# A change to a kernel

A Trainium2 kernel in Tile. Each change is traced through the code before it is run; then its result is given, and at the end why.

## The reference

~~~python
import jax, jax.numpy as jnp
from jax import lax
import numpy as np
D_MODEL = 1024
BATCH = 1
SEQ = 512
DEPTH = 1
N_HEADS = 8
HEAD_DIM = 64
D_ATT = N_HEADS * HEAD_DIM
IDX_HEADS = 8
IDX_DIM = 32
TOPK_MAX = 256
Q_BLOCK = 128
D_RNN = 1024
RNN_BLOCKS = 16
RNN_BW = D_RNN // RNN_BLOCKS
CONV_W = 4
LRU_C = 8.0
D_FF = 2816
EPS = 1e-6
SPLITS = (D_ATT, HEAD_DIM, HEAD_DIM, IDX_HEADS * IDX_DIM, IDX_DIM, IDX_HEADS,
          D_RNN, D_RNN, D_MODEL, D_MODEL)
N_IN = sum(SPLITS)
kernel_name = "hybrid_dsa_rglru_macaron"
def rmsnorm(x, g):
    x32 = x.astype(jnp.float32)
    y = x32 * lax.rsqrt(jnp.mean(x32 * x32, axis=-1, keepdims=True) + EPS)
    return (y * g.astype(jnp.float32)).astype(x.dtype)
def swiglu(x, w_gate, w_up, w_down):
    return (jax.nn.silu(x @ w_gate) * (x @ w_up)) @ w_down
def split_columns(z):
    offsets = [int(o) for o in np.cumsum(SPLITS)[:-1]]
    return jnp.split(z, offsets, axis=-1)
def causal_dwconv(x, w, b):
    c = x.shape[-1]
    y = lax.conv_general_dilated(
        x, w[:, None, :], window_strides=(1,), padding=[(CONV_W - 1, 0)],
        dimension_numbers=("NWC", "WIO", "NWC"), feature_group_count=c)
    return y + b
def block_diag_linear(x, w, b):
    bsz, s, _ = x.shape
    xb = x.reshape(bsz, s, RNN_BLOCKS, RNN_BW)
    return jnp.einsum("bsni,nij->bsnj", xb, w).reshape(bsz, s, D_RNN) + b
def rg_lru(x, w_a, b_a, w_x, b_x, lam):
    r = jax.nn.sigmoid(block_diag_linear(x, w_a, b_a).astype(jnp.float32))
    i = jax.nn.sigmoid(block_diag_linear(x, w_x, b_x).astype(jnp.float32))
    log_a = -LRU_C * r * jax.nn.softplus(-lam.astype(jnp.float32))
    a = jnp.exp(log_a)
    u = jnp.sqrt(-jnp.expm1(2.0 * log_a)) * i * x.astype(jnp.float32)
    def combine(left, right):
        a1, b1 = left
        a2, b2 = right
        return a1 * a2, a2 * b1 + b2
    _, h = lax.associative_scan(combine, (a, u), axis=1)
    return h.astype(x.dtype)
def dsa_attention(q, k, v, qi, ki, wi):
    bsz, s = k.shape[0], k.shape[1]
    topk = min(TOPK_MAX, s // 4)
    nb = s // Q_BLOCK
    key_pos = jnp.arange(s)
    def to_blocks(t):
        return jnp.moveaxis(t.reshape((bsz, nb, Q_BLOCK) + t.shape[2:]), 1, 0)
    def one_block(args):
        q_b, qi_b, wi_b, start = args
        q_pos = start + jnp.arange(Q_BLOCK)
        causal = key_pos[None, :] <= q_pos[:, None]
        logits = jnp.einsum("bqhd,bsd->bqhs", qi_b.astype(jnp.float32),
                            ki.astype(jnp.float32)) * (IDX_DIM ** -0.5)
        score = jnp.einsum("bqhs,bqh->bqs", jax.nn.relu(logits), wi_b.astype(jnp.float32))
        score = jnp.where(causal[None], score, -jnp.inf)
        _, idx = lax.top_k(score, topk)
        valid = idx <= q_pos[None, :, None]
        k_sel = jax.vmap(lambda kk, ii: kk[ii])(k, idx)
        v_sel = jax.vmap(lambda vv, ii: vv[ii])(v, idx)
        sc = jnp.einsum("bqhd,bqkd->bqhk", q_b, k_sel).astype(jnp.float32) * (HEAD_DIM ** -0.5)
        sc = jnp.where(valid[:, :, None, :], sc, -jnp.inf)
        p = jax.nn.softmax(sc, axis=-1)
        return jnp.einsum("bqhk,bqkd->bqhd", p.astype(v.dtype), v_sel)
    starts = jnp.arange(nb) * Q_BLOCK
    out = lax.map(one_block, (to_blocks(q), to_blocks(qi), to_blocks(wi), starts))
    return jnp.moveaxis(out, 0, 1).reshape(bsz, s, N_HEADS * HEAD_DIM)
def hybrid_mixer(h, w_in, conv_w, conv_b, rg_wa, rg_ba, rg_wx, rg_bx, rg_lam,
                 w_att_proj, w_rnn_proj, w_out):
    bsz, s, _ = h.shape
    z = h @ w_in
    q, k, v, qi, ki, wi, xr, gr, ga_logit, gr_logit = split_columns(z)
    att = dsa_attention(q.reshape(bsz, s, N_HEADS, HEAD_DIM), k, v,
                        qi.reshape(bsz, s, IDX_HEADS, IDX_DIM), ki,
                        wi * (IDX_HEADS ** -0.5))
    xr = causal_dwconv(xr, conv_w, conv_b)
    rnn = rg_lru(xr, rg_wa, rg_ba, rg_wx, rg_bx, rg_lam) * jax.nn.gelu(gr)
    merged = (jax.nn.sigmoid(ga_logit) * (att @ w_att_proj)
              + jax.nn.sigmoid(gr_logit) * (rnn @ w_rnn_proj))
    return merged @ w_out
def setup_inputs(seed: int = 0) -> dict:
    key = jax.random.key(seed)
    ks = jax.random.split(key, 24)
    f32 = jnp.float32
    def w(k, shape, fan_in):
        return jax.random.normal(k, shape, f32) * (fan_in ** -0.5)
    def gain(k, shape):
        return 1.0 + 0.01 * jax.random.normal(k, shape, f32)
    u = jax.random.uniform(ks[13], (DEPTH, D_RNN), f32, minval=0.9, maxval=0.999)
    a0 = u ** (1.0 / LRU_C)
    lam = jnp.log(a0) - jnp.log1p(-a0)
    return {
        "x": jax.random.normal(ks[0], (BATCH, SEQ, D_MODEL), f32),
        "ffn1_norm": gain(ks[1], (DEPTH, D_MODEL)),
        "ffn1_wg": w(ks[2], (DEPTH, D_MODEL, D_FF), D_MODEL),
        "ffn1_wu": w(ks[3], (DEPTH, D_MODEL, D_FF), D_MODEL),
        "ffn1_wd": w(ks[4], (DEPTH, D_FF, D_MODEL), D_FF),
        "mix_norm": gain(ks[5], (DEPTH, D_MODEL)),
        "w_in": w(ks[6], (DEPTH, D_MODEL, N_IN), D_MODEL),
        "conv_w": w(ks[7], (DEPTH, CONV_W, D_RNN), CONV_W),
        "conv_b": 0.01 * jax.random.normal(ks[8], (DEPTH, D_RNN), f32),
        "rg_wa": w(ks[9], (DEPTH, RNN_BLOCKS, RNN_BW, RNN_BW), RNN_BW),
        "rg_ba": 0.01 * jax.random.normal(ks[10], (DEPTH, D_RNN), f32),
        "rg_wx": w(ks[11], (DEPTH, RNN_BLOCKS, RNN_BW, RNN_BW), RNN_BW),
        "rg_bx": 0.01 * jax.random.normal(ks[12], (DEPTH, D_RNN), f32),
        "rg_lam": lam,
        "w_att_proj": w(ks[14], (DEPTH, D_ATT, D_MODEL), D_ATT),
        "w_rnn_proj": w(ks[15], (DEPTH, D_RNN, D_MODEL), D_RNN),
        "w_out": w(ks[16], (DEPTH, D_MODEL, D_MODEL), D_MODEL),
        "ffn2_norm": gain(ks[17], (DEPTH, D_MODEL)),
        "ffn2_wg": w(ks[18], (DEPTH, D_MODEL, D_FF), D_MODEL),
        "ffn2_wu": w(ks[19], (DEPTH, D_MODEL, D_FF), D_MODEL),
        "ffn2_wd": w(ks[20], (DEPTH, D_FF, D_MODEL), D_FF),
        "final_norm": gain(ks[21], (D_MODEL,)),
    }
def reference(x, ffn1_norm, ffn1_wg, ffn1_wu, ffn1_wd, mix_norm, w_in, conv_w, conv_b,
              rg_wa, rg_ba, rg_wx, rg_bx, rg_lam, w_att_proj, w_rnn_proj, w_out,
              ffn2_norm, ffn2_wg, ffn2_wu, ffn2_wd, final_norm):
    for l in range(DEPTH):
        x = x + 0.5 * swiglu(rmsnorm(x, ffn1_norm[l]), ffn1_wg[l], ffn1_wu[l], ffn1_wd[l])
        x = x + hybrid_mixer(rmsnorm(x, mix_norm[l]), w_in[l], conv_w[l], conv_b[l],
                             rg_wa[l], rg_ba[l], rg_wx[l], rg_bx[l], rg_lam[l],
                             w_att_proj[l], w_rnn_proj[l], w_out[l])
        x = x + 0.5 * swiglu(rmsnorm(x, ffn2_norm[l]), ffn2_wg[l], ffn2_wu[l], ffn2_wd[l])
    return rmsnorm(x, final_norm)
_drawn_inputs = setup_inputs
def setup_inputs(seed=0):
    import zlib
    import numpy as np
    out = dict(_drawn_inputs(seed))
    spreads = {}
    factors = {'ffn1_norm': 8.0,
     'mix_norm': 7.183,
     'conv_b': 12.101,
     'rg_ba': 64.0,
     'rg_bx': 64.0,
     'ffn2_norm': 55.463,
     'final_norm': 30.109}
    for name, (base, spread) in spreads.items():
        noise = np.random.default_rng([zlib.crc32(name.encode()), seed]).standard_normal(out[name].shape)
        drawn = base * np.exp(spread * noise) if base else spread * noise
        out[name] = __import__('jax').numpy.asarray(drawn.astype(out[name].dtype))
    for name, factor in factors.items():
        out[name] = (out[name] * factor).astype(out[name].dtype)
    return out
~~~

## The kernel

This version passes the check below. Parts that the changes do not touch are left out, as marked.

~~~python
from contextlib import ExitStack
import numpy as np
import concourse.bass as bass
import concourse.tile as tile
from concourse import mybir
from concourse._compat import with_exitstack
from concourse.masks import make_identity
F32 = mybir.dt.float32
F32R = mybir.dt.float32r
AF = mybir.ActivationFunctionType
ALU = mybir.AluOpType
P = 128
S = 512
D = 1024
KD = D // P
DFF = 2816
KF = DFF // P
NH = 8
HD = 64
TOPK = 128
QB = 128
NQ = S // QB
EPS = 1e-6
NEG = -3.0e38
TAKEN = -3.4e38
SPLIT = -3.2e38
ENGINES = {mybir.EngineType.PE, mybir.EngineType.DVE, mybir.EngineType.Activation, mybir.EngineType.Pool, mybir.EngineType.SP}
EARLY, LATE, SLACK, HEADS = 0.3, 1.0, 1.5, 4
AHEAD = 3
SLACKI = 2.5
GROUP = 2
AS = 3
SLOTS = 60
RAWS = 3
QLAG = 10.0
WARM = 8
# ... lines 37 to 45 stand in the diff
R4 R5 R6 R7 A0 A1 A2 A3 A4 A5 A6 A7 O0 O1 O2 O3 O4 O5 O6 O7
"""
V_G1, V_GM, V_G2, V_GF = 0, 8, 16, 24
V_CW, V_CB, V_BA, V_BX, V_LAM = 32, 64, 72, 80, 88
NV = 96
class Plan:
    HOP = {"PE": 0.2, "DVE": 0.12, "ACT": 0.12, "POOL": 0.15, "SP": 0.0, "DMA": 0.0}
    SAME = 0.08
    def __init__(self):
        self.clear()
    def clear(self):
        self.time = dict.fromkeys(("PE", "DVE", "ACT", "POOL", "SP", "DMA"), 0.0)
        self.ready, self.read, self.writer, self.table = {}, {}, {}, None
        self.live = {}
    def seen(self, name, by):
        writer = self.writer.get(name)
        if writer is None:
            return -1.0
        return self.ready[name] + ((0.0 if by == "PE" else self.SAME) if writer == by else self.HOP[writer])
    def engine(self, which, engine):
        return Planned(self, which, engine)
    def add(self, which, cost, outs, ins):
        start = self.time[which]
        for i in ins:
            start = max(start, self.seen(i.name, which))
        for o in outs:
            start = max(start, self.ready.get(o.name, -1.0), self.read.get(o.name, -1.0))
        end = self.time[which] = start + cost
        for i in ins:
            self.read[i.name] = max(end, self.read.get(i.name, 0.0))
        for o in outs:
            self.ready[o.name], self.writer[o.name] = end, which
    def copy(self, out, src, by="SP"):
        size = int(np.prod(out.shape)) * 4
        self.add(by, 0.65, (), (src,))
        if out.shape[0] == P:
            for n in (self.ready, self.read):
                self.time[by] = max(self.time[by], n.get(out.name, 0.0))
        self.time["DMA"] = max(self.time["DMA"], self.time[by]) + size / 3.4e5
        self.writer[out.name] = "DMA"
        self.ready[out.name] = self.read[src.name] = self.time["DMA"] + (3.0 if out.shape[0] == P else QLAG)
    def take(self, tag, tile):
        self.live.setdefault(tag, {})[tile.name] = False
        return tile
    def drop(self, *tiles):
        for held in self.live.values():
            for t in tiles:
                if t.name in held:
                    held[t.name] = True
    def free(self, tag, bufs):
        held, now = self.live.setdefault(tag, {}), self.time["PE"]
        for n in [n for n, dropped in held.items() if dropped and self.read.get(n, 0.0) + 0.2 < now]:
            del held[n]
        return bufs - len(held)
class Planned:
    TABLES = {"Exp": "exp", "Tanh": "exp", "Silu": "silu", "Sqrt": "sqrt", "Sigmoid": "sigmoid"}
    def __init__(self, plan, which, engine):
        self.plan, self.which, self.engine = plan, which, engine
    def cost(self, name, aps, args, summed):
        n = int(np.prod(aps[0].shape[1:]))
        if self.which == "PE":
            if name == "transpose":
                return 0.111
            n = int(np.prod(aps[2].shape[1:]))
            slow = 4 if aps[1].dtype == F32 or n < 256 else 1
            return max(n, 256 if slow == 1 else 128) * slow / 2400 + 0.0133
        if self.which == "ACT":
            table = self.TABLES.get(next((a.name for a in args if isinstance(a, AF)), None))
            held = self.plan.table
            same = not table or table == held or (table == "exp" and "Tanh" in str(args) and held in ("sigmoid", "silu"))
            self.plan.table = held if same else table
            load = 0.0 if same else 1.3
            half = 0.08 * (aps[0].shape[0] < P)
            columns = sum(a.shape[-1] == 1 for a in aps)
            return load + 0.1 + n / 1200 + half + 0.09 * (columns > 0) + 0.06 * (columns > 1) + 0.1 * summed
        if self.which == "DVE":
            fast = name in ("tensor_scalar", "tensor_copy") and all(bass.MemoryType.PSUM not in str(a.space) for a in aps)
            more = 0.06 * any(a.shape[-1] == 1 for a in aps[1:]) + 0.09 * (aps[0].shape[0] < P)
            if name == "max":
                return 0.115 + int(np.prod(aps[1].shape[1:])) / 960
# ... lines 126 to 131 left out
    def __getattr__(self, name):
        call = getattr(self.engine, name)
        def emit(*args, **kw):
            given = list(args) + list(kw.values())
            aps = [a for a in given if hasattr(a, "space")]
# ... lines 137 to 139 left out
            self.plan.add(self.which, self.cost(name, aps, given, "accum_out" in kw), outs, aps[1:])
# ... lines 141 to 143 left out
def hybrid_kernel(ctx, tc, xt, vec, w1u, w1d, wm, wki, wrg, watt, wrnn, wout, w2u, w2d, gf, out):
# ... lines 145 to 234 left out
    def norm_steps(*sums, blocks=range(NQ)):
        pc, n = psaux(), len(blocks)
        for i, a in enumerate(sums):
            if i:
                yield waits("PE", a)
            for j, b in enumerate(blocks):
# ... lines 241 to 253 left out
        A.activation(rstd[:, blocks[0] * QB:(blocks[-1] + 1) * QB], pb, AF.Copy)
# ... lines 255 to 263 left out
            plain, adds = nc.gpsimd.dma_start, lambda o, i: nc.gpsimd.dma_start(o, i, accum_op=ALU.add)
            return [
                [(queue.dma_start, self.s1, self.a21), (queue.dma_start, self.s3, self.a21)],
                [(adds, self.s1, self.a22), (adds, self.s3, self.a11)],
                [(plain, self.s2, self.s1)],
                [(adds, self.s2, self.a11)],
                [(plain, self.s4, self.s2)],
                [(adds, self.s4, self.a12)],
            ]
    def sums_in_turn(blocks, apart=1):
        lists = [b.stages(*[nc.gpsimd] * (apart > 1)) for b in blocks]
        return [[t for u, l in enumerate(lists) if 0 <= n - u <= 5 * apart and (n - u) % apart == 0
                 for t in l[(n - u) // apart]] for n in range(len(lists) + 5 * apart)]
    class Operands:
        def __init__(self, g):
            self.g, self.held, self.source = g, [], {}
            moving.update((n, []) for n in ("n11", "b21", "t2", "t1", "r", "q", "n22"))
            self.a, self.b, self.rs, self.qs = [], [], [], []
        def rounded(self, name, j, src, sign=1.0):
            if not self.held and not self.a[1:] and not moving["n11"]:
                for k in ("pth", "ptl"):
                    t = ptp.tile([P, NQ * S], F32R, tag=k, name=nm("cm"))
                    self.held.extend(t[:, i * S:(i + 1) * S] for i in range(NQ))
            o = self.held.pop(0) if self.held else slot(F32R, "cm")
            assert len(moving[name]) == j
            moving[name].append(o)
            self.source[name, j] = src
            A.activation(o[:, lo], src, AF.Copy, scale=sign)
        def remainder(self, name, j):
            o = moving[name][j]
            V.tensor_sub(o[:, hi], self.source[name, j], f(o[:, lo]))
        def negated(self, name, j):
            if name == "n22":
                self.rounded("n22", j, self.b[j][:, hi], -1.0)
            o = moving[name][j]
            V.scalar_tensor_tensor(o[:, hi], self.source[name, j], -1.0, f(o[:, lo]), op0=ALU.mult, op1=ALU.subtract)
        def moved(self, name, j):
            src = {"t1": lambda j: self.a[j][:, hi], "r": self.r, "q": self.q}[name](j)
            self.rounded(name, j, src)
            o = moving[name][j]
            A.activation(o[:, hi], src, AF.Copy, scale=-1.0)
            G.dma_start(o[:, hi], src, accum_op=ALU.add)
        def r(self, j):
            return self.rs[j // 2][:, (lo, hi)[j % 2]]
        def q(self, j):
            return self.qs[j // 2][:, (lo, hi)[j % 2]]
        def scaled(self, j):
            for got, name, k in ((self.a, "ca", j), (self.b, "cb", j + KD // 2)):
                got.append(slot(F32, name))
                V.scalar_tensor_tensor(got[j], x[k], col(self.g, k), rstd, op0=ALU.mult, op1=ALU.mult)
            self.rounded("n11", j, self.a[j][:, lo], -1.0)
            self.rounded("b21", j, self.b[j][:, lo])
        def first(self, j):
            if j % 2 == 0:
                self.rs.append(slot(F32, "cr"))
            a, b = self.a[j], self.b[j]
            V.tensor_sub(self.r(j), a[:, hi], b[:, hi])
            V.tensor_sub(a[:, hi], a[:, hi], a[:, lo])
        def second(self, j):
            a, b = self.a[j], self.b[j]
            V.tensor_sub(a[:, lo], b[:, hi], a[:, hi])
            self.rounded("t2", j, a[:, lo])
        def third(self, j):
            if j % 2 == 0:
                self.qs.append(slot(F32, "cq"))
            V.tensor_sub(self.q(j), self.b[j][:, lo], self.a[j][:, lo])
    class W:
        pass
    WIDE = (2, 5, 3)
    def weight_blocks(wu, f0, first):
        H = KD // 2 * P
        got = {}
        for w in range(first, KF - f0):
            u, v = (wu[f0 + w // 2 * 2 + i, w % 2] for i in range(2))
            got[w] = Blocks(u[:, :H], u[:, H:], v[:, :H], v[:, H:])
        return got
    def ffn_up(y, wu, n0, tiles, hs, g, norm, norm_at, waiting=(), given=(), ahead=None, blocks={}, wide=()):
        H = KD // 2 * P
        f0 = n0 + tiles
        count = KF - f0
# ... lines 344 to 350 stand in the diff
        def fetch():
            if len(raws) < len(direct):
                r = raw.tile([P, WMAX], F32, tag="raw", name=nm("wr"))
                Q.dma_start(r, wu[direct[len(raws)]])
                raws.append(r)
        def round_direct(d):
            split_.append(tuple(wsp.tile([P, WMAX], F32R, tag=t, name=nm(t)) for t in ("wh", "wl")))
            A.activation(split_[d][0], raws[d], AF.Copy)
        def rest_direct(d):
            V.tensor_sub(split_[d][1], raws[d], f(split_[d][0]))
        def results_direct(g_, u_):
            tg, h = work("tg"), slot(F32, "h")
            V.tensor_mul(tg, g_, rstd)
            V.tensor_mul(h, u_, rstd)
            yield
            A.activation(tg, tg, AF.Silu)
            yield
            V.tensor_mul(h, h, tg)
            hs.append(h)
        def load():
            w = loaded[0]
            loaded[0] += 1
            o = ws[w]
            n = f0 + w // 2 * 2
            u, v = wu[n, o.j], wu[n + 1, o.j]
            if w < 2 or blocks and w + 2 >= min(blocks):
                o.x = slot(F32, "a11"), slot(F32, "a12")
                for b in range(2):
                    Q.dma_start(o.x[b], u[:, b * H:(b + 1) * H])
            else:
                x_ = raw.tile([P, WMAX], F32, tag="raw", name=nm("wr"))
                o.x = x_[:, :H], x_[:, H:]
                Q.dma_start(x_, u)
            o.s1, o.s3, o.a22 = (slot(F32, t) for t in ("s1", "s3", "a22"))
            Q.dma_start(o.s1, v[:, :H])
            Q.dma_start(o.s3, v[:, :H])
            Q.dma_start(o.a22, v[:, H:])
            yield
            G.dma_start(o.s1, v[:, H:], accum_op=ALU.add)
            G.dma_start(o.s3, u[:, :H], accum_op=ALU.add)
        stream = []
        for p in (1, 2, 6, 5, 7):
            stream += [(p, 0), (p, 1)]
        stream += [(1, 2), (4, 0), (2, 2), (4, 1), (6, 2), (3, 0), (3, 1), (5, 2), (7, 2)]
        for w in range(3, count):
            stream += [(1, w), (2, w), (4, w - 1), (6, w), (3, w - 1), (5, w), (7, w)]
        w = count - 1
        stream[-3:] = [(5, w), (7, w), (3, w - 1), (4, w), (3, w)]
        units = []
        def add_weights(i):
            p, w = stream[i] if i < len(stream) else (0, 0)
            o = ws[w]
            if o.blocks:
                return
            if p == 6:
                o.s2 = slot(F32, "s2")
                V.tensor_add(o.s2, o.s1, o.x[0])
            if p == 3:
                o.s4 = slot(F32, "s4")
                V.tensor_add(o.s4, o.s2, o.x[1])
        def formed(i):
            return i < len(stream) and ws[stream[i][1]].blocks
        def fetch_pair(i):
            if formed(i) or formed(i + 1):
                r = pairs[i // 2] = raw.tile([P, WMAX], F32, tag="raw", name=nm("wr"))
                for n in range(2):
                    if formed(i + n):
                        p, b = stream[i + n][0], formed(i + n)
                        s_ = {1: b.a11, 2: b.a12, 3: b.s4, 4: b.a22, 5: b.s1, 6: b.s2, 7: b.s3}[p]
                        Q.dma_start(r[:, n * H:(n + 1) * H], s_)
        def prepare(i):
            if i >= LEAD:
                add_weights(i + 1)
            p, w = stream[i]
            o = ws[w]
            even = i // 2 * 2
            if i % 2 == 0:
                units.append([wsp.tile([P, WMAX], F32R, tag=t, name=nm(t)) for t in ("wh", "wl")])
            if formed(even) and formed(even + 1):
                if i % 2 == 0:
# ... lines 431 to 441 left out
        def products(i):
# ... lines 443 to 454 left out
            ms = moving[{1: "n11", 2: "b21", 6: "t2", 5: "t1", 7: "r", 4: "q", 3: "n22"}[p]]
            for j, m in enumerate(ms if p in o.wide else ()):
                T.matmul(both, h[:, j * P:(j + 1) * P], m, start=starts and j == 0, stop=False, **opens)
            for j, m in enumerate(ms):
                c = slice(j * P, (j + 1) * P)
                if p not in o.wide:
# ... lines 461 to 463 left out
        functions = []
        def function(t, o):
            if o.wide:
                functions.append(t)
# ... lines 468 to 471 left out
        def results(p, o, first):
            if p == 1:
                o.t1, o.t2 = (work("tg"), work("tg")) if o.j == 0 else (awork("tu"), awork("tu"))
                A.activation(o.t1[:, lo], o.beta[:, lo], AF.Copy)
            elif p == 2:
                V.tensor_sub(o.t1[:, lo], o.p2[:, lo], o.t1[:, lo])
                if p in o.wide:
                    V.tensor_add(o.t1[:, lo], o.t1[:, lo], o.p2[:, hi])
            elif p == 6:
                A.activation(o.t1[:, hi], o.beta[:, lo], AF.Copy)
            elif p == 7:
                A.activation(o.t2[:, hi], o.beta[:, lo], AF.Copy)
                V.tensor_add(o.t2[:, hi], o.gamma[:, lo], o.t2[:, hi])
                if 5 in o.wide:
                    V.tensor_add(o.t2[:, hi], o.t2[:, hi], o.gamma[:, hi])
                if o.j:
                    o.h2 = slot(F32, "h")
                    V.tensor_mul(o.h2[:, hi], o.t2[:, hi], first.t2[:, hi])
                else:
                    function(o.t2[:, hi], o)
            elif p == 4:
                if o.j:
                    V.tensor_mul(o.h2[:, lo], o.beta[:, lo], first.t2[:, lo])
                else:
                    A.activation(o.t2[:, lo], o.beta[:, lo], AF.Silu)
            elif p == 3:
                V.scalar_tensor_tensor(o.t1[:, hi], o.gamma[:, lo], -1.0, o.t1[:, hi], op0=ALU.mult, op1=ALU.subtract)
                if p in o.wide:
                    V.tensor_sub(o.t1[:, hi], o.t1[:, hi], o.gamma[:, hi])
                if o.j:
                    o.h1 = slot(F32, "h")
                    V.tensor_mul(o.h1, o.t1, first.t1)
                    hs.extend((o.h1, o.h2))
                else:
                    function(o.t1, o)
        def copies(p, o):
            if p == 1:
                o.t1, o.t2 = (work("tg"), work("tg")) if o.j == 0 else (awork("tu"), awork("tu"))
                o.c = slot(F32, "c")
                A.activation(o.c, o.beta, AF.Copy)
            elif p == 6:
                o.e = slot(F32, "e")
                A.activation(o.e, o.beta, AF.Copy)
            elif p == 7:
                o.g = slot(F32, "c")
                A.activation(o.g, o.beta, AF.Copy)
            elif p == 4:
                A.activation(o.t2[:, lo], o.beta[:, hi], AF.Copy)
        def reads(p, o, first):
            if p == 2:
                V.tensor_sub(o.c, o.p2, o.c)
                joined(o.t1[:, lo], o.c)
            elif p == 7:
                V.tensor_add(o.g, o.gamma, o.g)
                joined(o.t2[:, hi], o.g)
                if o.j:
                    o.h2 = slot(F32, "h")
                    V.tensor_mul(o.h2[:, hi], o.t2[:, hi], first.t2[:, hi])
                else:
                    function(o.t2[:, hi], o)
            elif p == 4:
                V.tensor_add(o.t2[:, lo], o.beta[:, lo], o.t2[:, lo])
                if o.j:
                    V.tensor_mul(o.h2[:, lo], o.t2[:, lo], first.t2[:, lo])
                else:
                    function(o.t2[:, lo], o)
            elif p == 3:
                V.tensor_add(o.e, o.gamma, o.e)
                V.scalar_tensor_tensor(o.t1[:, hi], o.e[:, lo], -1.0, o.e[:, hi], op0=ALU.mult, op1=ALU.subtract)
                if o.j:
                    o.h1 = slot(F32, "h")
                    V.tensor_mul(o.h1, o.t1, first.t1)
                    hs.extend((o.h1, o.h2))
                else:
                    function(o.t1, o)
        def step(i):
            ready = functions[:]
            functions.clear()
            p, w = stream[i - 1] if i else (0, 0)
            o, first = ws[w], ws[w - 1]
            if p and o.blocks:
                copies(p, o)
                if p in (2, 3):
                    reads(p, o, first)
            elif p:
                results(p, o, first)
            if i + LEAD < len(stream):
                prepare(i + LEAD)
            if p and o.blocks and p not in (2, 3):
                reads(p, o, first)
            for t in ready:
                A.activation(t, t, AF.Silu)
        D, K = 24 * 0.2267, 3 * 0.2267
        T0, R = len(direct) * D, norm_at[-1] + 1.3
        ops, events, loads, direct_results = Operands(g), [], {}, {}
        at = lambda t, fn, *args: events.append((t, len(events), fn, args))
        def product_direct(d, k):
            if k == 0:
                sums.append(psum(("aux", "mm")[direct[d][0] % 2]))
            gemm(sums[d], split_[d], y, range(KD), since=k, upto=k + 1)
        def load_first(w):
            if w not in loads:
                loads[w] = load()
            next(loads[w], None)
        def result_direct(key, *banks):
            if banks:
                direct_results[key] = results_direct(*banks)
            next(direct_results[key], None)
        for d in range(len(direct)):
            for k in range(KD):
                at(d * D + k * K, product_direct, d, k)
        for t in norm_at:
            at(t, next, norm, None)
        for d in range(2, len(direct)):
# ... lines 586 to 615 stand in the diff
        for d in range(0, len(direct), 2):
            t = T0 + 4.4 + 2.2 * (d + 4 - len(direct)) if d + 4 >= len(direct) else (d + 2) * D + 1
            at(t, lambda d=d: result_direct(d, *sums[d:d + 2]))
            at(t + 1.4, result_direct, d)
            at(t + 2.8, result_direct, d)
        def begin(until):
            while events and events[0][0] <= until:
                _, _, fn, args = events.pop(0)
                fn(*args)
        with tc.manual_schedule(engines=ENGINES):
            for _ in range(len(raws), RAWS + len(raws)):
                fetch()
# ... lines 628 to 634 stand in the diff
                begin(T0 + i * 1.42)
                products(i)
                step(i)
                if ahead:
                    ahead(i - len(stream))
# ... lines 640 to 646 stand in the diff
            step(len(stream))
            assert not functions and not events
    def halve(hs, n):
        if type(hs[n]) is not tuple:
            hh, hl = slot(F32R, "hh"), slot(F32R, "hl")
            split(hs[n], hh, hl)
            hs[n] = hh, hl
    class Down:
        pass
    def down_blocks(wd):
        part = lambda b, j: wd[b * (PAIRS // 2) + j // 2][:, j % 2 * S:(j % 2 + 1) * S]
        return [Blocks(*(part(b, j) for b in range(4))) for j in range(PAIRS)]
    def block_down(hs, wd, sums, blocks=None):
        d = Down()
        steps = [("D", 0, k) for k in range(PLAIN)] + [(p, j) for p in (1, 2, 5) for j in range(PAIRS)]
        for p in (6, 3):
            for j in range(PAIRS):
                steps += [(p, j)] + [("D", 1, (6, 3).index(p) * 2 + j // 3)] * (j in (2, 5))
        steps += [(7, j) for j in range(PAIRS)] + [("D", 1, k) for k in (4, 5)] + [(4, j) for j in range(PAIRS)]
        index = {s: i for i, s in enumerate(steps)}
        tasks = {}
        def task(i, *fs):
            tasks.setdefault(i, []).extend(fs)
        def block(b, j):
            i, half = b * (PAIRS // 2) + j // 2, j % 2 * S
            return wd[i][:, half:half + S]
        units, turned, ra, raws, s3, ones = {}, {}, {}, {}, {}, {}
        def source(i):
            if steps[i][0] == "D":
                _, h, k = steps[i]
                return wd[2 * PAIRS + h * (PLAIN // 2) + k // 2][:, k % 2 * S:(k % 2 + 1) * S]
            p, j = steps[i]
            b = blocks[j]
            return {1: b.a11, 2: b.a12, 3: b.s4, 4: b.a22, 5: b.s1, 6: b.s2, 7: b.s3}[p]
        def load_pair(i):
            raws[i] = raw.tile([P, WMAX], F32, tag="raw", name=nm("wr"))
            for n in range(2):
                Q.dma_start(raws[i][:, n * S:(n + 1) * S], source(i + n))
        def split_pair(i):
            units[i // 2] = [wsp.tile([P, WMAX], F32R, tag=t, name=nm(t)) for t in ("wh", "wl")]
            wsplit(raws.pop(i), *units[i // 2])
        def fetch(key, i):
            def load():
                raws[key] = raw.tile([P, WMAX], F32, tag="raw", name=nm("wr"))
                Q.dma_start(raws[key], wd[i])
            return load
        def unit(i, src):
            def split_():
                if i % 2 == 0:
                    units[i // 2] = [wsp.tile([P, WMAX], F32R, tag=t, name=nm(t)) for t in ("wh", "wl")]
                wsplit(src(), *(t[:, i % 2 * S:(i % 2 + 1) * S] for t in units[i // 2]))
            return split_
        a = lambda j: hs[PLAIN + 2 * j]
        b = lambda j: hs[PLAIN + 2 * j + 1]
        def differences(j):
            def subs():
                if j % 2 == 0:
                    ra[j // 2] = slot(F32, "cr")
                V.tensor_sub(ra[j // 2][:, (lo, hi)[j % 2]], a(j)[:, hi], b(j)[:, hi])
                V.tensor_sub(a(j)[:, hi], a(j)[:, hi], a(j)[:, lo])
            return subs
        SRC = {1: lambda j: a(j)[:, lo], 5: lambda j: a(j)[:, hi], 6: lambda j: a(j)[:, lo], 3: lambda j: b(j)[:, hi],
               7: lambda j: ra[j // 2][:, (lo, hi)[j % 2]], 4: lambda j: a(j)[:, lo], 2: lambda j: b(j)[:, lo]}
        def operand(p, j, soon):
            def make():
                o, src = slot(F32R, "cm"), SRC[p](j)
                turned[p, j] = o
                sign = -1.0 if p in (1, 3) else 1.0
                A.activation(o[:, lo], src, AF.Copy, scale=sign)
                if sign < 0:
                    V.scalar_tensor_tensor(o[:, hi], src, -1.0, f(o[:, lo]), op0=ALU.mult, op1=ALU.subtract)
                elif soon:
                    V.tensor_sub(o[:, hi], src, f(o[:, lo]))
                else:
                    A.activation(o[:, hi], src, AF.Copy, scale=-1.0)
                    G.dma_start(o[:, hi], src, accum_op=ALU.add)
            return make
        def moved_operand(i, p, j):
            if p == 1:
                task(j, differences(j))
# ... lines 727 to 734 left out
        for i, st in enumerate(steps):
            if blocks and i % 2 == 0:
                task(i - 4, lambda i=i: split_pair(i))
                task(i - 9, lambda i=i: load_pair(i))
            if blocks:
# ... lines 740 to 775 left out
            if p == 6:
# ... lines 777 to 779 left out
                def second(j=j):
                    V.tensor_add(sums[j], sums[j], ones[j])
                task(i - 9, one)
                task(i - 5, second)
# ... lines 784 to 790 left out
        for n, (first, last, key, i) in enumerate(used):
            at = first - 5
            if n >= RAWS:
                at = max(at, used[n - RAWS][1])
            assert at < first
            task(at, fetch(key, i))
# ... lines 797 to 828 left out
    def given(r):
# ... lines 830 to 834 left out
    with tc.manual_schedule(engines=ENGINES):
# ... lines 836 to 845 left out
        for i in range(3):
            for k in range(KD - CH, KD):
                mm3(WP[i], WS[i][1:], slice(k * P, (k + 1) * P), y[k], False, k == KD - 1)
            if not i:
                w = given(AH[0])
# ... lines 851 to 859 left out
    ffn_up(y, w1u, 2, DIRECT1, hs, V_G1, norm1, (-0.5, -0.4, -0.3, 0.3), ((WP[0], WP[1]), (WP[2], pu)), AH[1:], d1.tasks_at, wide=WIDE)
    BLOCKS2D = down_blocks(w2d)
    BLOCKS2U = weight_blocks(w2u, DIRECT2, UNITS)
# ... lines 863 to 866 left out
    def sums_until(part):
        if moved_sums[0] < part * len(sum_moves):
            c = len(paces) % 8
            paces.append(beat[:, c:c + 1])
            nc.vector.memset(paces[-1], 0.0)
            nc.gpsimd.tensor_copy(paces[-1], paces[-1])
        while moved_sums[0] < part * len(sum_moves):
            move, o, s_ = sum_moves[moved_sums[0]]
            move(o, s_)
            moved_sums[0] += 1
# ... lines 877 to 901 left out
    kinds = {
        "i": lambda t: wm[5 + t], "k": lambda t: wki, "v": lambda t: wm[4], "e": lambda t: wm[31 + t],
        "q": lambda t: wm[t], "x": lambda t: wm[7 + t], "g": lambda t: wm[15 + t], "r": lambda t: wm[31 + t],
        "a": lambda t: wm[23 + t], "R": lambda t: wrnn[t], "A": lambda t: watt[t], "O": lambda t: wout[t],
# ... lines 906 to 1002 left out
    with tc.manual_schedule(engines=ENGINES):
        assert min(d1.tasks) >= 0
        plan.clear()
# ... lines 1006 to 1049 left out
    AM, ready = {}, set()
# ... lines 1051 to 1056 left out
    def due(item, slack=None):
# ... lines 1058 to 1064 left out
        if key and key not in ready:
# ... lines 1066 to 1080 left out
    def masks():
# ... lines 1082 to 1092 left out
        for n in range(len(steps) + 4):
# ... lines 1094 to 1123 left out
            if n < len(steps):
# ... lines 1125 to 1129 left out
                if n == len(steps) - 1:
                    plan.drop(KI)
                    ready.add("index")
# ... lines 1133 to 1147 left out
    def head(qb, half, j, out, before):
# ... lines 1149 to 1205 left out
        ready.add((qb, half))
# ... lines 1207 to 1217 left out
    def tick():
# ... lines 1219 to 1221 left out
        moved = True
        while moved:
            moved = False
            heads = sum(i[2] for i in active)
            if todo and ready >= {"QS", "index"} and todo[0][0] in AM and heads < HEADS:
# ... lines 1227 to 1230 left out
            for item in sorted(active, key=lambda i: -i[2]):
                if due(item, item[3]):
                    moved = advance(active, item) or moved
# ... lines 1234 to 1241 left out
    def run_jobs():
# ... lines 1243 to 1245 left out
        for i, job in enumerate(jobs):
# ... lines 1247 to 1252 left out
            for k in range(n):
# ... lines 1254 to 1263 left out
                if k == 2:
                    due_sums = len(sum_groups) * (i + 1) // SUMJOBS if i < SUMS_FROM - 1 else len(sum_groups)
# ... lines 1266 to 1272 left out
                if i == SUMS_FROM and k == 0:
                    began = plan.time["PE"]
                if i >= SUMS_FROM and k in (1, 3):
                    sums_until(SUMS_PART * min((plan.time["PE"] - began) / SUMS_TIME, 1.0))
# ... lines 1277 to 1293 left out
    def index_key(ps):
# ... lines 1295 to 1310 left out
        ready.add("KI")
        plan.drop(pw, kw)
    def index_query(t):
        def then(ps):
# ... lines 1315 to 1324 left out
            for j in range(4):
# ... lines 1326 to 1330 left out
                ready.add(4 * t + j + 1)
            plan.drop(qh, ql)
        return then
    def normalize():
        yield waits("PE", acc, late=0.1)
        yield from norm_steps(acc)
        ready.add("norm")
# ... lines 1338 to 1372 left out
    def query(t):
        def then(ps):
# ... lines 1375 to 1384 left out
            if t == 3:
# ... lines 1386 to 1388 left out
                ready.add("QS")
        return then
    def recurrent(t):
        def then(ps):
# ... lines 1393 to 1426 left out
            gates.clear()
# ... lines 1428 to 1536 left out
    def split_attention():
        while active or todo:
            yield waits("SP")
        for at in ATT:
            yield waits("ACT", at, slots=2)
            h, l = slot(F32R, "ath"), slot(F32R, "atl")
            A.activation(h, at, AF.Copy)
            yield waits("DVE", h)
            V.tensor_sub(l, at, f(h))
            plan.drop(at)
            AT.append((h, l))
    yn = Late(lambda: YN)
    uses = {
# ... lines 1550 to 1558 left out
        "R": lambda t: (Late(lambda: RN), merge_rnn),
# ... lines 1560 to 1672 left out
    ffn_up(y2, w2u, 0, DIRECT2, hs, V_G2, norm_steps(acc), (2.73, 3.2, 3.4, 4.78, 5.3), ahead=tasks_at, blocks=BLOCKS2U, wide=WIDE)
# ... lines 1674 to 1706 left out
def _layout(i):
    def blocks(d):
# ... lines 1709 to 1722 left out
    return {
# ... lines 1724 to 1726 left out
        "w1d": blocks(i["ffn1_wd"]),
# ... lines 1728 to 1734 left out
        "w2d": blocks(i["ffn2_wd"]),
        "gf": i["final_norm"].reshape(-1),
    }
def kernel(**inputs):
# ... lines 1739 to 1742 left out
    args = [nc.dram_tensor(k, v.shape, mybir.dt.from_np(v.dtype), kind="ExternalInput").ap() for k, v in arrays.items()]
    args.append(nc.dram_tensor("out", (S, D), F32, kind="ExternalOutput").ap())
# ... lines 1745 to 1748 left out
~~~

## The check

Each version is built for the chip and then run in the instruction-level simulator with its race detector on. The run must end, and the outputs must be finite and agree with the reference within bounds. A version can fail by a data race, a semaphore race, a deadlock, NaN or inf, wrong values, a read of memory that it has not written, or a refusal by the build. The simulator fills memory that was never written with NaN and refuses most reads of bytes that still belong to an earlier tile. Tile gives a tile its slot at its first write; tiles of one tag take their slots in the order in which the code first writes them, while other ready work may be reordered; a deadlock over slots is found when the kernel is built.

## Change 1, to the kernel above

~~~diff
--- before.py
+++ after.py
@@ -37,9 +37,9 @@
 HS = S // 2
 LEAD = 4
 PLAIN, PAIRS, TAIL = 6, 8, 3
-DIRECT1, DIRECT2 = 2, 4
+DIRECT1, DIRECT2 = 4, 4
 SUMJOBS = 48
-UNITS, SUMS_FROM, SUMS_PART, SUMS_STEPS, SUMS_TIME = 6, 37, 0.8, 44, 145
+UNITS, SUMS_FROM, SUMS_PART, DIRECT_PART, SUMS_STEPS, SUMS_TIME = 6, 37, 0.8, 0.1, 44, 145
 ORDER = """
 i0 i1 k0 v0 e0 e1 q0 q1 x0 x1 x2 x3 g0 a0 x4 g1 g2 q2 q3 g3 r2 r3
 x5 a1 x6 r4 g4 x7 a2 g5 g6 r5 r6 g7 a3 a4 a5 r7 a6 a7 R0 R1 R2 R3
@@ -344,7 +344,7 @@
         ws = [W() for _ in range(count)]
         for w, o in enumerate(ws):
             o.j, o.blocks = w % 2, blocks.get(w)
-            o.wide = range(1, 8) if o.blocks else wide if w > 1 else ()
+            o.wide = range(1, 8) if o.blocks else wide
         loaded, pairs = [0], {}
         direct = [(n, j) for n in range(n0, f0) for j in range(2)]
         raws, split_, sums, gates = list(given), [], [], []
@@ -586,30 +586,31 @@
             t = (d - 2) * D
             at(max(t, norm_at[-1]) + 0.1, round_direct, d)
             at(max(t, R + 2.5) + 1.2, rest_direct, d)
-            if d + 1 < len(direct):
+            if d >= len(given):
                 at(max(t, R + 2.5) + 1.3, fetch)
-        t = max(R, T0 - 21.5)
         for n, banks in enumerate(waiting):
             at(R + n, result_direct, "w%d" % n, *banks)
             at(R + 0.5 + n, result_direct, "w%d" % n)
             at(R + 4.6 + n / 2, result_direct, "w%d" % n)
-            t = R + 2.4
         for w in range(2):
-            at(max(0.3, T0 - 21.5) + 2.5 * w, load_first, w)
-            at(max(0.32, T0 - 21.48) + 2.5 * w, load_first, w)
+            at(R + 2.7 + 2.7 * w, load_first, w)
+            at(R + 2.72 + 2.7 * w, load_first, w)
+        if blocks:
+            for d in range(1, 7):
+                at(R + 2.5 + 5.4 * d, sums_until, SUMS_PART + DIRECT_PART * d / 6)
         for j in range(KD // 2):
+            t = T0 - 30 + 4.2 * j
             at(t, ops.scaled, j)
             at(t + 1.35, ops.first, j)
             at(t + 2.1, ops.negated, "n11", j)
             at(t + 2.5, ops.moved, "t1", j)
-            t += 2.5
-            at(T0 - 2.5, ops.remainder, "b21", j)
-            at(T0 - 2.2, ops.second, j)
-            at(T0 - 2.0 + 1.3 * j, ops.moved, "r", j)
-            at(T0 - 0.6, ops.remainder, "t2", j)
-            at(T0 + 4.3 + 1.4 * (j // 2), ops.third, j)
-            at(T0 + 5.7 + 1.4 * (j // 2), ops.moved, "q", j)
-            at(T0 + 13 + 1.4 * (j // 2), ops.negated, "n22", j)
+            at(T0 - 11 + 0.6 * j, ops.remainder, "b21", j)
+            at(T0 - 8.5 + 0.8 * j, ops.second, j)
+            at(T0 - 7.4 + 1.3 * j, ops.moved, "r", j)
+            at(T0 - 4.4 + 0.6 * j, ops.remainder, "t2", j)
+            at(T0 - 1.2 + 1.4 * (j // 2), ops.third, j)
+            at(T0 + 1 + 1.2 * j, ops.moved, "q", j)
+            at(T0 + 11 + 1.4 * (j // 2), ops.negated, "n22", j)
         for i in range(LEAD):
             at(T0 - 3.5 + i // 2, prepare, i)
         at(T0 - 0.2, add_weights, LEAD)
@@ -628,7 +629,8 @@
             for d in range(2):
                 round_direct(d)
                 rest_direct(d)
-                fetch()
+                if not given:
+                    fetch()
             events.sort()
             load_ = iter(())
             for i in range(len(stream)):
@@ -640,7 +642,7 @@
                 if i % 14 == 12 and i // 14 < PLAIN:
                     halve(hs, i // 14)
                 if blocks and i % 2 == 0:
-                    sums_until(SUMS_PART + (1 - SUMS_PART) * min(1.0, i / SUMS_STEPS))
+                    sums_until(SUMS_PART + DIRECT_PART + (1 - SUMS_PART - DIRECT_PART) * min(1.0, i / SUMS_STEPS))
                 if i % 7 == 1 and loaded[0] < count - len(blocks):
                     load_ = load()
                 next(load_, None)
~~~

### Trace

1. The diff in order.
   - `DIRECT1` goes from 2 to 4. In the first `ffn_up` this gives 8 direct units and `count` 16 instead of 18.
   - `DIRECT_PART` = 0.1 is added.
   - `o.wide` loses its `if w > 1 else ()`, so units 0 and 1 get `wide` as well.
   - The condition on the fetch event becomes `d >= len(given)`.
   - `load_first` moves to R + 2.7 and R + 5.4 (slots a11, a12, s1, s3, a22).
   - New `sums_until` events are added when `blocks` is set (`beat` columns, DRAM sums).
   - Every `ops.*` event gets a new time (slots ca, cb, cr, cm, cq; tags pth, ptl).
   - The initial `fetch()` runs only when nothing is given.
   - The in-stream `sums_until` ramp starts at 0.9.

2. `DIRECT1`: `f0` = 2 + 4 = 6 and `count` = 22 - 6 = 16, so there are 8 pairs. Before the pairs, `hs` gets 2 waiting and 4 direct tiles, which is 6 = `PLAIN`. D = 24 * 0.2267 = 5.44, T0 = 8D = 43.5 and R = 0.3 + 1.3 = 1.6. Direct results append at t + 2.8, the last (d = 6) at T0 + 11.6. The first pair appends after `(3, 1)`, stream index 16, about T0 + 23. The order of `hs` holds, and `halve` at i = 12, 26, ..., 82 finds its tiles.

3. Fetches. Is each raw written before `round_direct` reads it? The start makes `RAWS` = 3 fetches beyond the given ones. The length of `AH` is in left-out lines. With 3 given, raws reach 6, and the events at d = 3 and 4 bring 8. Each of these follows `rest_direct(d)` by 0.1, so an older raw has had its last reader emitted. The second call has nothing given: 3 + 2 + 3 = 8, the same sequence as before. Later calls do nothing because of `len(raws) < len(direct)`. This closes.

4. Operand times. Is any source overwritten before its reader?
   - `scaled(3)` is at T0 - 17.4, `first` at -16.05, `negated("n11")` at -15.3 and `moved("t1")` at -14.9.
   - `remainder("b21")` runs from -11 to -9.2.
   - `second` overwrites `a[:, lo]` from -8.5 to -6.1, after the n11 readers.
   - `remainder("t2")` is at -4.4 or later, after `second(3)`.
   - `r` runs from -7.4 to -3.5, and its product `(7, 0)` is at T0 + 11.4.
   - `third` is at -1.2 and +0.2, `q` from +1 to +4.6, and its product `(4, 0)` at T0 + 15.6.
   - n22 is at +11 to +12.4, and its product `(3, 0)` at T0 + 21.3.

   All of these are emitted before use, and the `len(moving[name]) == j` assert sees j in order.

5. Slots. Can the earlier requests block for ever? Operands wanted just before T0 may wait for the last `y` tiles. Those are read by `product_direct(7, k)` on TensorE, whose weights were split near T0 - 15, ahead on both queues. TensorE therefore finishes without the blocked requests. The absolute total depends on left-out lines, and the set after T0 is nearly the old one. No cycle shows.

6. `sums_until`. Does the index overrun, or do the sums come later than before? The events carry 0.8 + 0.1 * d / 6, at most 0.9, and the last is at 6.6 + 2.5 + 32.4 = 41.5, before T0. In the stream the ramp is 0.9 + 0.1 * i / 44, never below the old 0.8 + 0.2 * i / 44. At i = 44 the float sum rounds to 1.0, so exactly `len(sum_moves)` moves are made. The function is called only with `blocks`, after its definition. The memset on VectorE and the copy on GpSimd touch SBUF only, which both engines may do. The list order is unchanged, so the sums come only earlier.

7. `wide` for units 0 and 1, the products. Is the moving operand complete? `T.matmul(both, ..., m, ...)` needs both halves of `m`. The halves are b21 at T0 - 9.2 for `(2, 0)` at T0 + 2.8, t1 well before `(5, 0)`, and n22 before `(3, 0)`. One matmul has 512 fp32 columns, one bank, which the Trainium skill's PSUM page allows. The matching adds in `results` (`o.p2[:, hi]`, `o.gamma[:, hi]`) are guarded by `p in o.wide`. This half agrees.

8. `wide` also steers `function`: `if o.wide: functions.append(t)`. The tile is then not activated at once. In `step`, `ready = functions[:]` is taken and cleared first, then `results(p, o, first)` runs, then `prepare`, and only at the end `A.activation(t, t, AF.Silu)`. An append in step s therefore gets its Silu at the end of step s + 1. Does a reader come in step s + 1?

9. Run by hand. The stream begins (1,0) (1,1) (2,0) (2,1) (6,0) (6,1) (5,0) (5,1) (7,0) (7,1), indices 0 to 9.
   - `step(9)` handles `(7, 0)`: `o.j` is 0, so `function(o.t2[:, hi], o)` appends. Before the change `o.wide` was `()`, so it was not deferred.
   - `step(10)` handles `(7, 1)`: `ready` holds t2[:, hi]. `results` first emits `V.tensor_mul(o.h2[:, hi], o.t2[:, hi], first.t2[:, hi])`, with `first = ws[0]`, and the Silu of that tile follows at the end of the step.

   The multiply reads the gate without Silu. Tile orders the two as a read followed by a write of the same tile, so there is no race, only the wrong order.

10. The same for p = 3: `(3, 0)` is index 15 and `(3, 1)` is index 16. `step(16)` appends `o.t1`. `step(17)` emits `V.tensor_mul(o.h1, o.t1, first.t1)` and then the Silu. All of `h1` is wrong. p = 4 is unaffected, because its Silu is issued directly in `results`.

11. A middle pair for contrast: `(7, 2)` is index 18 and `(7, 3)` is index 25, seven steps apart. `(3, 2)` and `(3, 3)` are also seven apart, so the deferred Silu lands first. Only units 0 and 1 are adjacent, and the removed `if w > 1 else ()` had kept them out. Could a left-out line undo this? The printed branch appends, and the only printed consumer of `functions` is the loop at the end of `step`.

12. Size. In each `ffn_up`, one and a half of 22 hidden tiles become up * gate instead of up * silu(gate). Where the gate is strongly negative, silu is near 0 while the raw gate is large, and the norm gains are about 8 and 55. The error in the output is a large fraction, but everything stays finite.

13. Weighing: the late Silu is certain on every schedule, since emission order fixes it. Fetches, operand order and sums close. Slot pressure is the only remaining doubt, and no cycle appears. The forecast is a version that builds and runs to the end with finite, wrong outputs.

Verdict before the run: it gives wrong values (chance of passing: 4 in 100).

### Result

The version gave wrong values.

~~~text
output 0 (1, 512, 1024): relative error 5.663e-01 (under 2e-2 is asked for); farthest at (0, 261, 819): -61.42059326171875 for 28.0541934967041
~~~

## Trying a fix

Steps 8 to 10 found this fault. The relative error 5.663e-01 against 2e-2, with the finite -61.42059326171875 for 28.0541934967041, fits `h2[:, hi]` and `h1` multiplied by gates before their Silu. Unit 0 must be activated in its own step, yet stay wide.

~~~diff
--- before.py
+++ after.py
@@ -464,5 +464,5 @@
         functions = []
         def function(t, o):
-            if o.wide:
+            if o.wide and o is not ws[0]:
                 functions.append(t)
             else:
~~~

Unit 0 takes again the branch of `function` that it took before the change, so its Silu should precede both multiplies of unit 1. Its wide products and their matching adds stay. Later pairs have seven steps between gate and reader, so their deferral remains safe. The left-out branch likely activates at once. No slot or count changes; a second fault hidden in the wide products or the moved operands is the remaining risk, and a small one. Chance of passing: 88 in 100.

The patched version passed the check.

The run confirms that activating unit 0 in its own step closes the fault; the patched version was not run on a chip. The patch cures it and gives up only unit 0's put-off Silu. That `function` activates at once in its left-out branch was guessed. "Later pairs have seven steps between gate and reader" is false for the last pair: two steps for p = 3, six for p = 7, and in the second call, where `reads` puts off p = 4 too, five for p = 4. All are still safe.

## Why change 1 failed

Emission order fixes which value a multiply reads, so a put-off Silu must be emitted before the multiply that reads its tile. The rule comes from the code of `step`, and both calls of `ffn_up` run it. In the passing kernel the empty `wide` of the first two units protected these lines. A chip would compute the same wrong product; not run there.

The trace in hindsight. The forecast was right. Steps 8 to 10 decided it, and recounting the stream gives the same indices.

Step 2 is false in one number, "about T0 + 23": `hs.extend` for (3, 1) runs in `step(17)`, at T0 + 17 * 1.42, about T0 + 24.1. The order of `hs` is unaffected.

Step 7 is false in one detail: the add of `o.gamma[:, hi]` under p = 7 is guarded by `5 in o.wide`, not by `p in o.wide`. Its conclusion stands, because 5 is in `WIDE`. Step 6's "called only with `blocks`" holds inside `ffn_up` alone, since `run_jobs` calls `sums_until` too.

Step 3 left the length of `AH` open, step 5 left the slot total open, and step 9's "not deferred" rests on the left-out branch of `function`. The patched version relies on that same branch and passed. It also ran to the end, so the doubt in step 5 about blocking did not come true here, and no second fault showed.

To carry over. When a flag that selects a product form is extended to more units, check what else reads it: here it also delayed the Silu by one step, so each consumer's distance in the `stream` had to be counted, above all for the first pair, whose members are adjacent.
